# A change to a kernel

A Trainium2 kernel in Tile for eight cores. Each change is traced through the code before it is run; then its result is given, and at the end why.

## The inputs

From the reference program:

~~~python
D_MODEL = 1024
BATCH = 1
SEQ = 2048
DEPTH = 1
CHUNK = 64
POOL_WIDTH = D_MODEL // 2
POOL_GROUPS = 4
POOL_GROUP_DIM = POOL_WIDTH // POOL_GROUPS
POOL_WINDOWS = (2, 4, 8, 16)
CONV_WIDTH = D_MODEL // 2
CONV_K = 31
D_FF = 4 * D_MODEL
IN_COLS = POOL_WIDTH + 2 * CONV_WIDTH + 2 * D_MODEL
EPS = 1e-6
kernel_name = "hybrid_pool_conformer_conv_gated_block"
_drawn_inputs = setup_float32
def setup_float32(seed: int = 0) -> dict:
    key = jax.random.key(0)
    ks = jax.random.split(key, 20)
    L, D = DEPTH, D_MODEL
    nrm = lambda k, shape, fan_in: jax.random.normal(k, shape, jnp.float32) * (fan_in ** -0.5)
    gain = lambda k, shape: 1.0 + 0.05 * jax.random.normal(k, shape, jnp.float32)
    return {
        "x": jax.random.normal(ks[0], (BATCH, SEQ, D), jnp.float32),
        "norm_mix_pre": gain(ks[1], (L, D)),
        "w_in": nrm(ks[2], (L, D, IN_COLS), D),
        "pool_w": nrm(ks[3], (L, POOL_GROUPS, POOL_GROUP_DIM, POOL_GROUP_DIM), POOL_GROUP_DIM),
        "pool_scale": gain(ks[4], (L, POOL_WIDTH)),
        "w_pool_out": nrm(ks[5], (L, POOL_WIDTH, D), POOL_WIDTH),
        "conv_w": nrm(ks[6], (L, CONV_K, CONV_WIDTH), CONV_K),
        "conv_b": 0.02 * jax.random.normal(ks[7], (L, CONV_WIDTH), jnp.float32),
        "conv_ln_g": gain(ks[8], (L, CONV_WIDTH)),
        "conv_ln_b": 0.02 * jax.random.normal(ks[9], (L, CONV_WIDTH), jnp.float32),
        "w_conv_out": nrm(ks[10], (L, CONV_WIDTH, D), CONV_WIDTH),
        "w_o": nrm(ks[11], (L, D, D), D),
        "norm_mix_post": gain(ks[12], (L, D)),
        "norm_mlp_pre": gain(ks[13], (L, D)),
        "w_up": nrm(ks[14], (L, D, D_FF), D),
        "w_down": nrm(ks[15], (L, D_FF, D), D_FF),
        "norm_mlp_post": gain(ks[16], (L, D)),
    }
def setup_float32(seed=0):
    import zlib
    import numpy as np
    out = dict(_drawn_inputs(seed))
    spreads = {}
    factors = {'conv_b': 3.583, 'conv_ln_b': 6.818}
    for name, (base, spread) in spreads.items():
        noise = np.random.default_rng([zlib.crc32(name.encode()), seed]).standard_normal(out[name].shape)
        drawn = base * np.exp(spread * noise) if base else spread * noise
        out[name] = __import__('jax').numpy.asarray(drawn.astype(out[name].dtype))
    for name, factor in factors.items():
        out[name] = (out[name] * factor).astype(out[name].dtype)
    return out
def setup_inputs():
    return {k: jnp.asarray(v).astype(jnp.bfloat16) for k, v in setup_float32(0).items()}
~~~

## The kernel

This version passes the check below. Lines that stand in the diff are not repeated here, as marked.

~~~python
# ... lines 1 to 3 stand in the diff
BF = mybir.dt.bfloat16
F32 = mybir.dt.float32
ACT = mybir.ActivationFunctionType
ALU = mybir.AluOpType
D = 1024
S = 2048
R = 256
H = 32
# ... lines 12 to 26 stand in the diff
    out = outs[0]
    x = ins["x"]
    pid_s = nc.sync.partition_id()
# ... lines 30 to 46 stand in the diff
        def seq(name, shape, dt_):
            n = mybir.dt.size(dt_)
            for d_ in shape[1:]:
                n *= d_
            t = at(name, shape, dt_, eoff[0])
            eoff[0] += (n + 31) // 32 * 32
# ... lines 53 to 77 stand in the diff
            nc.sync.dma_start(out=t[:], in_=src)
            return t
# ... lines 80 to 143 stand in the diff
        v = seq("v", [128, 4, RH], BF)
# ... lines 145 to 175 stand in the diff
            wn = 2 << g
            tmp = sp.tile([128, 16], F32, name="ptmp")
            nc.gpsimd.tensor_tensor(tmp[:], cur[:, H:H + 16], cst[:, 1 + g * 16:17 + g * 16], ALU.mult)
# ... lines 179 to 313 stand in the diff
                inc = cc.remote_dma_broadcast_einops(every[:], res[:, rt, :], remote_sem=recv, repeat="R p f -> S p R f")
                cc.wait_inc(recv, inc, acquire=[every[:]])
            o = out[0, :, :].rearrange("(r t p) f -> t p r f", r=8, t=2)
            nc.sync.dma_start(out=o[rt], in_=every[:])
~~~

## The check

Each version is built for the chip and then run in the instruction-level simulator with its race detector on. The run must end, and the outputs must be finite and agree with the reference within bounds. A version can fail by a data race, a semaphore race, a deadlock, NaN or inf, wrong values, a read of memory that it has not written, or a refusal by the build. The simulator fills memory that was never written with NaN and refuses most reads of bytes that still belong to an earlier tile. Tile gives a tile its slot at its first write; tiles of one tag take their slots in the order in which the code first writes them, while other ready work may be reordered; a deadlock over slots is found when the kernel is built.

## Change 1, to the kernel above

~~~diff
--- before.py
+++ after.py
@@ -1,3 +1,4 @@
+import contextlib
 import numpy as np
 import concourse.bass as bass
 from concourse import mybir
@@ -12,15 +13,18 @@
 RH = R + H
 FF = 4096
 EPS = 1e-6
+KB = 1024
+VW = 284
 def input_shard_spec():
     return {}
 def _consts():
-    t = np.zeros((8, 128, 65), np.float32)
+    t = np.zeros((8, 128, 97), np.float32)
     for c in range(8):
         t[c, :, 0] = 0.0 if c == 0 else 1.0
         for g, w in enumerate((2, 4, 8, 16)):
             for i in range(16):
                 t[c, :, 1 + g * 16 + i] = 1.0 / min(c * R + i + 1, w)
+        t[c, :, 65:97] = np.tile(np.eye(32, dtype=np.float32), (4, 1))
     return t
 def kernel(tc, ins, outs):
     nc = tc.nc
@@ -30,17 +34,12 @@
     pid_a = nc.scalar.partition_id()
     cst_d = nc.inline_tensor(_consts(), name="cst_tab")
     idn_d = nc.inline_tensor(np.eye(128, dtype=np.float32), name="idn_tab")
-    import contextlib
     with contextlib.ExitStack() as ctx:
         cp = ctx.enter_context(tc.sbuf_pool(name="cp", bufs=1))
         sp = ctx.enter_context(tc.sbuf_pool(name="sp", bufs=2))
-        KB = 1024
         A0, B0, C0, D0, E0 = 0, 56 * KB, 72 * KB, 88 * KB, 136 * KB
         offs = {}
         def at(name, shape, dt_, off):
-            n = 1
-            for d_ in shape[1:]:
-                n *= d_
             offs[name] = off
             return cp.tile(shape, dt_, name=name, tag=name, offset=off)
         eoff = [E0]
@@ -53,25 +52,21 @@
             return t
         ps = ctx.enter_context(tc.psum_pool(name="ps", bufs=4))
         pn = ctx.enter_context(tc.psum_pool(name="pn", bufs=2))
+        def pst(name, dt_=F32):
+            return ps.tile([128, 512], dt_, name=name, tag="mm")
         xa = seq("xa", [128, 2, D], BF)
         xh = seq("xh", [H, D], BF)
+        cst = seq("cst", [128, 97], F32)
+        idf = seq("idf", [128, 128], F32)
+        idb = seq("idb", [128, 128], BF)
+        g1r = seq("g1r", [8, 128], BF)
+        nc.gpsimd.dma_start(out=idf[:], in_=idn_d[:, :])
         nc.sync.dma_start(out=xa[:, 0, :], in_=x[0, bass.ds(pid_s * R, 128), :])
-        nc.scalar.dma_start(out=xh[:], in_=x[0, bass.ds((pid_a * R + (S - H)) % S, H), :])
-        nc.sync.dma_start(out=xa[:, 1, :], in_=x[0, bass.ds(pid_s * R + 128, 128), :])
-        cst = seq("cst", [128, 65], F32)
+        nc.scalar.dma_start(out=xa[:, 1, :], in_=x[0, bass.ds(pid_a * R + 128, 128), :])
+        nc.gpsimd.dma_start(out=g1r[:], in_=ins["norm_mix_pre"][0, :].rearrange("(r p) -> r p", p=128))
+        nc.sync.dma_start(out=xh[:], in_=x[0, bass.ds((pid_s * R + (S - H)) % S, H), :])
         nc.scalar.dma_start(out=cst[:], in_=cst_d[bass.ds(pid_a, 1), :, :].rearrange("o p f -> (o p) f"))
-        idf = seq("idf", [128, 128], F32)
-        nc.gpsimd.dma_start(out=idf[:], in_=idn_d[:, :])
-        idb = seq("idb", [128, 128], BF)
-        nc.vector.tensor_copy(idb[:], idf[:])
-        vrow = seq("vrow", [32, 128], BF)
-        for nm, r0, n in (("norm_mix_pre", 0, 8), ("norm_mlp_pre", 8, 8), ("pool_scale", 16, 4),
-                          ("conv_b", 20, 4), ("conv_ln_g", 24, 4), ("conv_ln_b", 28, 4)):
-            nc.gpsimd.dma_start(out=vrow[r0:r0 + n, :], in_=ins[nm][0, :].rearrange("(r p) -> r p", p=128))
-        cwr = seq("cwr", [124, 128], BF)
-        nc.gpsimd.dma_start(out=cwr[:], in_=ins["conv_w"][0, :, :].rearrange("k (c p) -> (k c) p", p=128))
-        pw = seq("pw", [128, 4, 128], BF)
-        nc.gpsimd.dma_start(out=pw[:], in_=ins["pool_w"][0, :, :, :].rearrange("g c d -> c g d"))
+        nc.scalar.preload_act_table(ACT.Sigmoid)
         w_in = ins["w_in"][0, :, :].rearrange("(k p) n -> p k n", p=128)
         def wload(src, k, n, nm, off):
             t = at(nm, [128, k, n], BF, off)
@@ -80,64 +75,96 @@
         glu_w = []
         for c in range(2):
             t = at(f"wglu{c}", [128, 8, 2, 256], BF, A0 + 8 * KB * c)
-            for h in range(2):
+            for h in (1, 0):
                 nc.sync.dma_start(out=t[:, :, h, :], in_=w_in[:, :, 512 + h * 512 + c * 256: 512 + h * 512 + c * 256 + 256])
             glu_w.append(t)
+        cwr = seq("cwr", [128, 4, 32], BF)
+        nc.gpsimd.memset(cwr[:], 0.0)
+        cw = ins["conv_w"]
+        nc.gpsimd.dma_start(out=cwr[0:16, 1:4, :], in_=cw[0, 0:3, :].rearrange("j (G c) -> G j c", c=32))
+        for q in range(1, 8):
+            nc.gpsimd.dma_start(out=cwr[16 * q:16 * q + 16, :, :], in_=cw[0, 4 * q - 1:4 * q + 3, :].rearrange("j (G c) -> G j c", c=32))
+        vrow = seq("vrow", [24, 128], BF)
+        for nm, r0, n in (("pool_scale", 0, 4), ("conv_b", 4, 4), ("conv_ln_g", 8, 4), ("conv_ln_b", 12, 4), ("norm_mlp_pre", 16, 8)):
+            nc.scalar.dma_start(out=vrow[r0:r0 + n, :], in_=ins[nm][0, :].rearrange("(r p) -> r p", p=128))
         wpool = wload(w_in[:, :, 0:512], 8, 512, "wpool", A0 + 16 * KB)
-        wg = [wload(w_in[:, :, 1536 + 512 * i: 1536 + 512 * (i + 1)], 8, 512, f"wg{i}", A0 + (24 + 8 * i) * KB) for i in range(4)]
+        pw = seq("pw", [128, 4, 128], BF)
+        wg = [wload(w_in[:, :, 1536 + 512 * i: 1536 + 512 * (i + 1)], 8, 512, f"wg{i}", A0 + (24 + 8 * i) * KB) for i in range(2)]
+        nc.scalar.dma_start(out=pw[:], in_=ins["pool_w"][0, :, :, :].rearrange("g c d -> c g d"))
+        wg += [wload(w_in[:, :, 1536 + 512 * i: 1536 + 512 * (i + 1)], 8, 512, f"wg{i}", A0 + (24 + 8 * i) * KB) for i in range(2, 4)]
         wpo = wload(ins["w_pool_out"][0, :, :].rearrange("(k p) n -> p k n", p=128), 4, 1024, "wpo", B0)
         wco = wload(ins["w_conv_out"][0, :, :].rearrange("(k p) n -> p k n", p=128), 4, 1024, "wco", B0 + 8 * KB)
         w_o = ins["w_o"][0, :, :].rearrange("(k p) n -> p k n", p=128)
         wo = [wload(w_o[:, 4 * i:4 * i + 4, :], 4, 1024, f"wo{i}", C0 + 8 * KB * i) for i in range(2)]
         w_up = ins["w_up"][0, :, :].rearrange("(k p) n -> p k n", p=128)
-        wup = [wload(w_up[:, :, 512 * i:512 * (i + 1)], 8, 512, f"wup{i}", D0 + 8 * KB * i if i < 6 else A0 + 8 * KB * (i - 6)) for i in range(2)]
+        def load_up(i):
+            off = D0 + 8 * KB * i if i < 6 else A0 + 8 * KB * (i - 6)
+            return wload(w_up[:, :, 512 * i:512 * (i + 1)], 8, 512, f"wup{i}", off)
+        wup = [load_up(i) for i in range(5)]
         gpost = seq("gpost", [128, D], BF)
         nc.gpsimd.dma_start(out=gpost[:], in_=ins["norm_mix_post"][0:1, :].to_broadcast([128, D]))
         gmlp = seq("gmlp", [128, D], BF)
         nc.gpsimd.dma_start(out=gmlp[:], in_=ins["norm_mlp_post"][0:1, :].to_broadcast([128, D]))
-        mhalf = seq("mhalf", [128, 2], F32)
-        nc.gpsimd.memset(mhalf[:], -0.5)
         ones = seq("ones", [128, 128], BF)
-        nc.gpsimd.memset(ones[:], 1.0)
-        vT = seq("vT", [128, 32], F32)
-        pt = ps.tile([128, 512], BF, name="pt", tag="mm")
-        nc.tensor.transpose(pt[:, :32], vrow[:], idb[:32, :32])
-        nc.vector.tensor_copy(vT[:], pt[:, :32])
-        cwT = seq("cwT", [128, 124], F32)
-        pt2 = ps.tile([128, 512], BF, name="pt2", tag="mm")
-        nc.tensor.transpose(pt2[:, :124], cwr[:], idb[:124, :124])
-        nc.vector.tensor_copy(cwT[:], pt2[:, :124])
-        def rstd_of(ss, n, nm, np_=128, w=1):
-            ms = sp.tile([128, 2], F32, name=nm + "_ms", tag="ms")
-            nc.vector.tensor_scalar(ms[:np_, :w], ss, 1.0 / n, EPS, ALU.mult, ALU.add)
-            rs = sp.tile([128, 2], F32, name=nm + "_rs", tag="rs")
-            nc.gpsimd.tensor_tensor(rs[:np_, :w], ms[:np_, :w], mhalf[:np_, :w], ALU.pow)
+        nc.vector.memset(ones[:], 1.0)
+        mhalf = seq("mhalf", [128, 256], F32)
+        nc.vector.memset(mhalf[:], -0.5)
+        onf = seq("onf", [128, 128], F32)
+        nc.vector.memset(onf[:], 1.0)
+        warm = at("warm", [128, 512], BF, D0 + 40 * KB)
+        nc.vector.memset(warm[:], 0.0)
+        nc.vector.tensor_copy(idb[:], idf[:])
+        pw0 = pst("pwarm")
+        for i in range(14):
+            nc.tensor.matmul(pw0[:], lhsT=ones[:], rhs=warm[:], start=True, stop=True)
+        def pow_half(dst, src, w):
+            nc.gpsimd.tensor_tensor(dst, src, mhalf[:src.shape[0], :w], ALU.pow)
+        def small(nm):
+            return sp.tile([128, 1], F32, name=nm, tag=nm)
+        hT = seq("hT", [128, 8, RH], BF)
+        dgs = [seq(f"dg{i}", [128, 128], BF) for i in range(3)]
+        g1T = seq("g1T", [128, 8], F32)
+        ptg = pst("ptg", BF)
+        nc.tensor.transpose(ptg[:, :8], g1r[:], idb[:8, :8])
+        ss = [small(f"ss{i}") for i in range(4)]
+        junk = sp.tile([128, D], BF, name="junk", tag="junk", bufs=1)
+        nc.scalar.activation(junk[:], xa[:, 1, :], ACT.Square, accum_out=ss[1][:])
+        junk = sp.tile([128, D], BF, name="junk", tag="junk", bufs=1)
+        nc.vector.tensor_tensor_reduce(junk[:], xa[:, 0, :], xa[:, 0, :], 1.0, 0.0, ALU.mult, ALU.add, ss[0][:])
+        junk = sp.tile([128, D], BF, name="junk", tag="junk", bufs=1)
+        nc.scalar.activation(junk[:H, :512], xh[:, 512:], ACT.Square, accum_out=ss[3][:H, :])
+        def diag_of(i, n):
+            ms = small(f"ms{i}")
+            nc.vector.tensor_scalar(ms[:n, :], ss[i][:n, :], 1.0 / D, EPS, ALU.mult, ALU.add)
+            rs = small(f"rs{i}")
+            pow_half(rs[:n, :], ms[:n, :], 1)
             return rs
-        hT = seq("hT", [128, 8, RH], BF)
-        parts = [(xh[:, :], H, 0), (xa[:, 0, :], 128, H), (xa[:, 1, :], 128, H + 128)]
-        diags = []
-        for i, (xt, n, c0) in enumerate(parts):
-            ss = sp.tile([128, 1], F32, name=f"ss{i}")
-            junk = sp.tile([128, D], BF, name=f"junk{i}", tag="junk", bufs=1)
-            if i == 1:
-                nc.vector.tensor_tensor_reduce(junk[:n, :], xt, xt, 1.0, 0.0, ALU.mult, ALU.add, ss[:n, :])
+        rs0 = diag_of(0, 128)
+        nc.vector.tensor_scalar(dgs[0][:], idb[:], rs0[:], None, ALU.mult)
+        rs1 = diag_of(1, 128)
+        nc.vector.tensor_scalar(dgs[1][:], idb[:], rs1[:], None, ALU.mult)
+        junk = sp.tile([128, D], BF, name="junk", tag="junk", bufs=1)
+        nc.vector.tensor_tensor_reduce(junk[:H, :512], xh[:, :512], xh[:, :512], 1.0, 0.0, ALU.mult, ALU.add, ss[2][:H, :])
+        nc.vector.tensor_tensor(ss[2][:H, :], ss[2][:H, :], ss[3][:H, :], ALU.add)
+        rs2_ = diag_of(2, H)
+        nc.vector.tensor_scalar(dgs[2][:H, :H], idb[:H, :H], rs2_[:H, :], cst[:H, 0:1], ALU.mult, ALU.mult)
+        nc.vector.tensor_copy(g1T[:], ptg[:, :8])
+        pTs = []
+        for k in range(8):
+            if k % 4 == 0:
+                pTa = pn.tile([128, D], F32, name="pTa", tag="nat")
+                pTs += [pTa[:, 0:512], pTa[:, 512:1024]]
+            elif k % 4 > 1:
+                pTs.append(pst("pT")[:])
+        for k in range(8):
+            for i in (0, 1):
+                nc.tensor.matmul(pTs[k][:, H + 128 * i:H + 128 * i + 128], lhsT=xa[:, i, k * 128:(k + 1) * 128], rhs=dgs[i][:], start=True, stop=True)
+        for k in range(8):
+            nc.tensor.matmul(pTs[k][:, 0:H], lhsT=xh[:, k * 128:(k + 1) * 128], rhs=dgs[2][:H, :H], start=True, stop=True)
+            if k % 2 == 0:
+                nc.vector.tensor_scalar(hT[:, k, :], pTs[k][:, :RH], g1T[:, k:k + 1], None, ALU.mult)
             else:
-                nc.scalar.activation(junk[:n, :], xt, ACT.Square, accum_out=ss[:n, :])
-            rs = rstd_of(ss[:n, :], D, f"n1_{i}", n)
-            dg = seq(f"dg{i}", [128, 128], BF)
-            if i == 0:
-                nc.vector.tensor_scalar(dg[:n, :n], idb[:n, :n], rs[:n, 0:1], cst[:n, 0:1], ALU.mult, ALU.mult)
-            else:
-                nc.vector.tensor_scalar(dg[:n, :n], idb[:n, :n], rs[:n, 0:1], None, ALU.mult)
-            diags.append(dg)
-        for k in range(8):
-            p = ps.tile([128, 512], F32, name="pT", tag="mm")
-            for i, (xt, n, c0) in enumerate(parts):
-                nc.tensor.matmul(p[:, c0:c0 + n], lhsT=xt[:, k * 128:(k + 1) * 128], rhs=diags[i][:n, :n], start=True, stop=True)
-            if k % 2 == 0:
-                nc.vector.tensor_scalar(hT[:, k, :], p[:, :RH], vT[:, k:k + 1], None, ALU.mult)
-            else:
-                nc.scalar.activation(hT[:, k, :], p[:, :RH], ACT.Copy, scale=vT[:, k:k + 1])
+                nc.scalar.activation(hT[:, k, :], pTs[k][:, :RH], ACT.Copy, scale=g1T[:, k:k + 1])
         def mm(p, w, rhs, nk):
             for k in range(nk):
                 nc.tensor.matmul(p, lhsT=w(k), rhs=rhs(k), start=(k == 0), stop=(k == nk - 1))
@@ -145,31 +172,48 @@
         for ct in range(4):
             w = glu_w[ct // 2]
             cs = slice((ct % 2) * 128, (ct % 2) * 128 + 128)
-            pg = ps.tile([128, 512], F32, name="pg", tag="mm")
+            pg = pst("pg")
             mm(pg[:, :RH], lambda k: w[:, k, 1, cs], lambda k: hT[:, k, :], 8)
-            sg = sp.tile([128, RH], BF, name="sg")
+            sg = sp.tile([128, RH], BF, name="sg", tag="bh", bufs=4)
             nc.scalar.activation(sg[:], pg[:, :RH], ACT.Sigmoid)
-            pa = ps.tile([128, 512], F32, name="pa", tag="mm")
+            pa = pst("pa")
             mm(pa[:, :RH], lambda k: w[:, k, 0, cs], lambda k: hT[:, k, :], 8)
             nc.vector.tensor_tensor(v[:, ct, :], pa[:, :RH], sg[:], ALU.mult)
-        dgs = [at(f"dgs{i}", [128, 31, 128], BF, D0 + (16 + 8 * i) * KB) for i in range(4)]
-        for ct in range(4):
-            for k in range(31):
-                j = k * 4 + ct
-                if k % 2:
-                    nc.gpsimd.tensor_scalar(dgs[ct][:, k, :], idb[:], cwT[:, j:j + 1], None, ALU.mult)
+        vT = seq("vT", [128, 24], F32)
+        pt = pst("pt", BF)
+        nc.tensor.transpose(pt[:, :24], vrow[:], idb[:24, :24])
+        nc.tensor.transpose(pt[:, 128:256], cwr[:].rearrange("p j c -> p (j c)"), idb[:])
+        nc.vector.tensor_copy(vT[:], pt[:, :24])
+        wq = seq("wq", [128, 128], BF)
+        nc.vector.tensor_copy(wq[:], pt[:, 128:256])
+        msk = seq("msk", [128, 32], BF)
+        nc.vector.tensor_copy(msk[:], cst[:, 65:97])
+        vs = seq("vs", [128, 4, R], BF)
+        V = seq("V", [128, 4, 4, VW], BF)
+        sga = seq("sga", [128, 8, R], BF)
+        sgb = seq("sgb", [128, 8, R], BF)
+        wst = at("wst", [128, 128, 32], BF, D0 + 40 * KB)
+        for h in range(4):
+            hs = slice(32 * h, 32 * h + 32)
+            nc.gpsimd.tensor_tensor(wst[:, hs, :], msk[:, None, :].to_broadcast([128, 32, 32]),
+                                    wq[:, hs, None].to_broadcast([128, 32, 32]), ALU.mult)
+        for g in range(4):
+            for j in range(4):
+                o_, i_ = V[32 * j:32 * j + 32, g, :, :], v[32 * g:32 * g + 32, :, 1 + j:1 + j + VW]
+                if j == 3:
+                    nc.scalar.copy(o_, i_)
                 else:
-                    nc.vector.tensor_scalar(dgs[ct][:, k, :], idb[:], cwT[:, j:j + 1], None, ALU.mult)
+                    nc.vector.tensor_copy(o_, i_)
         pooled = seq("pooled", [128, 4, R], BF)
         for g in range(4):
-            pu = ps.tile([128, 512], F32, name="pu", tag="mm")
+            pu = pst("pu")
             mm(pu[:, :RH], lambda k: wpool[:, k, g * 128:(g + 1) * 128], lambda k: hT[:, k, :], 8)
-            u = sp.tile([128, RH], F32, name="u")
+            u = sp.tile([128, RH], F32, name="u", tag="f1k", bufs=6)
             nc.scalar.copy(u[:], pu[:, :RH])
             cur, lo = u, 0
             for j in range(g + 1):
                 sh = 1 << j
-                nxt = sp.tile([128, RH], F32, name=f"ws{j}", tag="ws")
+                nxt = sp.tile([128, RH], F32, name=f"ws{j}", tag="f1k", bufs=6)
                 lo += sh
                 nc.gpsimd.tensor_tensor(nxt[:, lo:], cur[:, lo:], cur[:, lo - sh:RH - sh], ALU.add)
                 cur = nxt
@@ -179,135 +223,178 @@
             nc.gpsimd.tensor_tensor(pooled[:, g, 0:16], tmp[:], u[:, H:H + 16], ALU.subtract)
             nc.vector.scalar_tensor_tensor(pooled[:, g, 16:], cur[:, H + 16:], 1.0 / wn, u[:, H + 16:], ALU.mult, ALU.subtract)
         mixed = seq("mixed", [128, 4, R], BF)
-        vc = seq("vc", [128, 4, R], F32)
         vcb = seq("vcb", [128, 4, R], BF)
         vsq = seq("vsq", [128, 4, R], BF)
-        sga = seq("sga", [128, 8, R], BF)
-        sgb = seq("sgb", [128, 8, R], BF)
         def gates(dst, half, ts):
             for t in ts:
-                pgt = ps.tile([128, 512], F32, name="pgt", tag="mm")
+                pgt = pst("pgt")
                 w = wg[half * 2 + t // 4]
                 mm(pgt[:, :R], lambda k: w[:, k, (t % 4) * 128:(t % 4) * 128 + 128], lambda k: hT[:, k, H:], 8)
                 nc.scalar.activation(dst[:, t, :], pgt[:, :R], ACT.Sigmoid)
         gates(sga, 0, range(8))
         for ct in range(4):
-            pc = ps.tile([128, 512], F32, name="pc", tag="mm")
-            for k in range(31):
-                nc.tensor.matmul(pc[:, :R], lhsT=dgs[ct][:, k, :], rhs=v[:, ct, 2 + k:2 + k + R], start=(k == 0), stop=(k == 30))
-            nc.vector.tensor_scalar(vc[:, ct, :], pc[:, :R], vT[:, 20 + ct:21 + ct], None, ALU.add)
-            nc.vector.tensor_copy(vcb[:, ct, :], vc[:, ct, :])
-            nc.scalar.activation(vsq[:, ct, :], vc[:, ct, :], ACT.Square)
+            pc = pst("pc")
+            for q in range(8):
+                for g in range(4):
+                    nc.tensor.matmul(pc[32 * g:32 * g + 32, :R], lhsT=wst[:, q * 16 + ct * 4 + g, :], rhs=V[:, g, ct, 4 * q:4 * q + R],
+                                     start=(q == 0), stop=(q == 7), tile_position=(0, 32 * g))
+            nc.scalar.activation(vsq[:, ct, :], pc[:, :R], ACT.Square, bias=vT[:, 4 + ct:5 + ct])
+            nc.vector.tensor_scalar(vcb[:, ct, :], pc[:, :R], vT[:, 4 + ct:5 + ct], None, ALU.add)
         for g in range(4):
-            pm = ps.tile([128, 512], F32, name="pm", tag="mm")
+            pm = pst("pm")
             nc.tensor.matmul(pm[:, :R], lhsT=pw[:, g, :], rhs=pooled[:, g, :], start=True, stop=True)
-            nc.scalar.activation(mixed[:, g, :], pm[:, :R], ACT.Copy, scale=vT[:, 16 + g:17 + g])
-        mA = seq("mA", [128, 8, R], BF)
-        for t in range(8):
-            pA = ps.tile([128, 512], F32, name="pA", tag="mm")
-            mm(pA[:, :R], lambda k: wpo[:, k, t * 128:(t + 1) * 128], lambda k: mixed[:, k, :], 4)
-            nc.vector.tensor_tensor(mA[:, t, :], pA[:, :R], sga[:, t, :], ALU.mult)
-        wup += [wload(w_up[:, :, 512 * i:512 * (i + 1)], 8, 512, f"wup{i}", D0 + 8 * KB * i if i < 6 else A0 + 8 * KB * (i - 6)) for i in range(2, 8)]
-        st = ps.tile([128, 512], F32, name="st", tag="mm")
-        for rt in range(2):
-            rs_ = slice(rt * 128, rt * 128 + 128)
-            for ct in range(4):
-                nc.tensor.matmul(st[:, rt:rt + 1], lhsT=vcb[:, ct, rs_], rhs=ones[:, 0:1], start=(ct == 0), stop=(ct == 3))
-            for ct in range(4):
-                nc.tensor.matmul(st[:, 2 + rt:3 + rt], lhsT=vsq[:, ct, rs_], rhs=ones[:, 0:1], start=(ct == 0), stop=(ct == 3))
+            nc.scalar.activation(mixed[:, g, :], pm[:, :R], ACT.Copy, scale=vT[:, g:g + 1])
+        st = pst("st")
+        for ct in range(4):
+            nc.tensor.matmul(st[:, 0:R], lhsT=ones[:], rhs=vcb[:, ct, :], start=(ct == 0), stop=(ct == 3))
+        for ct in range(4):
+            nc.tensor.matmul(st[:, R:2 * R], lhsT=ones[:], rhs=vsq[:, ct, :], start=(ct == 0), stop=(ct == 3))
+        mu = seq("mu", [128, R], F32)
+        lrs = seq("lrs", [128, R], F32)
+        var = sp.tile([128, R], F32, name="var", tag="f1k", bufs=6)
+        nc.scalar.activation(var[:], st[:, 0:R], ACT.Square, scale=1.0 / 512)
+        nc.vector.tensor_scalar(mu[:], st[:, 0:R], 1.0 / 512, None, ALU.mult)
+        nc.vector.scalar_tensor_tensor(var[:], st[:, R:2 * R], 1.0 / 512, var[:], ALU.mult, ALU.subtract)
+        nc.vector.tensor_scalar(var[:], var[:], 0.0, EPS, ALU.max, ALU.add)
+        pow_half(lrs[:], var[:], R)
         gates(sgb, 1, range(8))
-        mu = seq("mu", [128, 2], F32)
-        nc.vector.tensor_scalar(mu[:], st[:, 0:2], 1.0 / 512, None, ALU.mult)
-        mu2 = seq("mu2", [128, 2], F32)
-        nc.vector.tensor_tensor(mu2[:], mu[:], mu[:], ALU.mult)
-        var = seq("var", [128, 2], F32)
-        nc.vector.scalar_tensor_tensor(var[:], st[:, 2:4], 1.0 / 512, mu2[:], ALU.mult, ALU.subtract)
-        nc.vector.tensor_scalar(var[:], var[:], 0.0, EPS, ALU.max, ALU.add)
-        lrs = seq("lrs", [128, 2], F32)
-        nc.gpsimd.tensor_tensor(lrs[:], var[:], mhalf[:], ALU.pow)
-        lmr = seq("lmr", [128, 2], F32)
-        nc.vector.tensor_tensor(lmr[:], mu[:], lrs[:], ALU.mult)
-        onf = seq("onf", [128, 128], F32)
-        nc.gpsimd.memset(onf[:], 1.0)
-        pb = ps.tile([128, 512], F32, name="pb", tag="mm")
-        bc = seq("bc", [128, 512], F32)
-        for q, src in ((0, lrs), (1, lmr)):
-            for rt in range(2):
-                df = sp.tile([128, 128], F32, name="df")
-                nc.vector.tensor_scalar(df[:], idf[:], src[:, rt:rt + 1], None, ALU.mult)
-                nc.tensor.matmul(pb[:, q * 256 + rt * 128: q * 256 + rt * 128 + 128], lhsT=onf[:], rhs=df[:], start=True, stop=True)
-        nc.vector.tensor_copy(bc[:], pb[:])
-        vs = seq("vs", [128, 4, R], BF)
-        for ct in range(4):
-            t1 = sp.tile([128, R], F32, name="ln1", tag="ln")
-            t2 = t3 = t1
-            nc.vector.tensor_tensor(t1[:], vc[:, ct, :], bc[:, 0:256], ALU.mult)
-            nc.vector.tensor_tensor(t2[:], t1[:], bc[:, 256:512], ALU.subtract)
-            nc.vector.tensor_scalar(t3[:], t2[:], vT[:, 24 + ct:25 + ct], vT[:, 28 + ct:29 + ct], ALU.mult, ALU.add)
-            t4 = sp.tile([128, R], BF, name="ln4")
-            nc.scalar.activation(t4[:], t3[:], ACT.Sigmoid)
-            nc.vector.tensor_tensor(vs[:, ct, :], t3[:], t4[:], ALU.mult)
+        cen = []
+        for ct in range(4):
+            t1 = sp.tile([128, R], F32, name="cen", tag="f1k", bufs=6)
+            nc.vector.tensor_tensor(t1[:], vcb[:, ct, :], mu[:], ALU.subtract)
+            cen.append(t1)
+        for ct in range(4):
+            yl = sp.tile([128, R], BF, name="yl", tag="bh", bufs=4)
+            nc.vector.tensor_tensor(yl[:], cen[ct][:], lrs[:], ALU.mult)
+            t4 = sp.tile([128, R], BF, name="ln4", tag="bh", bufs=4)
+            nc.scalar.activation(t4[:], yl[:], ACT.Sigmoid, scale=vT[:, 8 + ct:9 + ct], bias=vT[:, 12 + ct:13 + ct])
+            nc.vector.tensor_scalar(yl[:], yl[:], vT[:, 8 + ct:9 + ct], vT[:, 12 + ct:13 + ct], ALU.mult, ALU.add)
+            nc.vector.tensor_tensor(vs[:, ct, :], yl[:], t4[:], ALU.mult)
+        wup += [load_up(i) for i in range(5, 8)]
         mg = seq("mg", [128, 8, R], BF)
         for t in range(8):
-            pB = ps.tile([128, 512], F32, name="pB", tag="mm")
+            pA = pst("pA")
+            mm(pA[:, :R], lambda k: wpo[:, k, t * 128:(t + 1) * 128], lambda k: mixed[:, k, :], 4)
+            nc.vector.tensor_tensor(mg[:, t, :], pA[:, :R], sga[:, t, :], ALU.mult)
+        for t in range(8):
+            pB = pst("pB")
             mm(pB[:, :R], lambda k: wco[:, k, t * 128:(t + 1) * 128], lambda k: vs[:, k, :], 4)
-            t5 = sp.tile([128, R], BF, name="mb")
+            t5 = sp.tile([128, R], BF, name="mb", tag="bh", bufs=4)
             nc.vector.tensor_tensor(t5[:], pB[:, :R], sgb[:, t, :], ALU.mult)
-            nc.vector.tensor_tensor(mg[:, t, :], t5[:], mA[:, t, :], ALU.add)
-        x1 = at("x1", [128, 2, D], F32, offs["vc"])
+            nc.vector.tensor_tensor(mg[:, t, :], t5[:], mg[:, t, :], ALU.add)
+        w_dn = ins["w_down"][0, :, :].rearrange("(k p) n -> p k n", p=128)
+        wdn = [wload(w_dn[:, 4 * i:4 * i + 4, :], 4, 1024, f"wdn{i}", [A0 + 16 * KB, A0 + 24 * KB, A0 + 32 * KB, A0 + 40 * KB, A0 + 48 * KB, B0, B0 + 8 * KB][i]) for i in range(7)]
+        x1 = at("x1", [128, 2, D], F32, offs["pooled"])
+        x1b = at("x1b", [128, 2, D], BF, offs["v"])
         h2T = at("h2T", [128, 8, R], BF, offs["hT"])
-        for rt in range(2):
+        bc2 = seq("bc2", [128, R], F32)
+        ups = at("ups", [128, 32, R], BF, offs["V"])
+        rs_o = [None, None]
+        def mean_sq(sa, sb, nm):
+            ms = small(nm)
+            nc.vector.tensor_scalar(sa[:], sa[:], 1.0 / D, EPS, ALU.mult, ALU.add)
+            nc.vector.tensor_scalar(ms[:], sb[:], 1.0 / D, sa[:], ALU.mult, ALU.add)
+            rs = sp.tile([128, 1], F32, name=nm + "r", tag=nm + "r")
+            pow_half(rs[:], ms[:], 1)
+            return rs
+        def oproj(rt):
             po = pn.tile([128, D], F32, name="po", tag="nat")
-            for h in range(2):
+            sq = [small("ssa"), small("ssb")]
+            for h in range(2):
+                hs = slice(h * 512, h * 512 + 512)
                 for k in range(8):
-                    nc.tensor.matmul(po[:, h * 512:(h + 1) * 512], lhsT=mg[:, k, rt * 128:(rt + 1) * 128],
-                                     rhs=wo[k // 4][:, k % 4, h * 512:(h + 1) * 512], start=(k == 0), stop=(k == 7))
-            ss = sp.tile([128, 1], F32, name="sso")
-            junk = sp.tile([128, D], BF, name="junko", tag="junk", bufs=1)
-            nc.scalar.activation(junk[:], po[:], ACT.Square, accum_out=ss[:])
-            rs = rstd_of(ss[:], D, "n2")
-            nc.vector.scalar_tensor_tensor(x1[:, rt, :], po[:], rs[:, 0:1], gpost[:], ALU.mult, ALU.mult)
-            nc.gpsimd.tensor_tensor(x1[:, rt, :], x1[:, rt, :], xa[:, rt, :], ALU.add)
-            ss2 = sp.tile([128, 1], F32, name="ss2")
-            junk = sp.tile([128, D], BF, name="junkp", tag="junk", bufs=1)
-            nc.scalar.activation(junk[:], x1[:, rt, :], ACT.Square, accum_out=ss2[:])
-            rs2 = rstd_of(ss2[:], D, "n3")
-            h2 = sp.tile([128, D], BF, name="h2")
-            nc.vector.tensor_scalar(h2[:], x1[:, rt, :], rs2[:, 0:1], None, ALU.mult)
-            for k2 in range(2):
+                    nc.tensor.matmul(po[:, hs], lhsT=mg[:, k, rt * 128:(rt + 1) * 128], rhs=wo[k // 4][:, k % 4, hs], start=(k == 0), stop=(k == 7))
+                jk = sp.tile([128, D], BF, name="junk", tag="junk", bufs=1)
+                nc.scalar.activation(jk[:, :512], po[:, hs], ACT.Square, accum_out=sq[h][:])
+                nc.vector.tensor_tensor(x1[:, rt, hs], po[:, hs], gpost[:, hs], ALU.mult)
+            rs_o[rt] = mean_sq(sq[0], sq[1], f"mso{rt}")
+            for h in range(2):
+                hs = slice(h * 512, h * 512 + 512)
+                nc.vector.scalar_tensor_tensor(x1b[:, rt, hs], x1[:, rt, hs], rs_o[rt][:], xa[:, rt, hs], ALU.mult, ALU.add)
+        def trans(rt):
+            for h in range(2):
                 p = ps.tile([128, 4, 128], BF, name="p2T", tag="mm")
                 for k in range(4):
-                    nc.tensor.transpose(p[:, k, :], h2[:, (k2 * 4 + k) * 128:(k2 * 4 + k + 1) * 128], idb[:])
-                for k in range(4):
-                    kk = k2 * 4 + k
-                    if k % 2:
-                        nc.scalar.activation(h2T[:, kk, rt * 128:(rt + 1) * 128], p[:, k, :], ACT.Copy, scale=vT[:, 8 + kk:9 + kk])
-                    else:
-                        nc.vector.tensor_scalar(h2T[:, kk, rt * 128:(rt + 1) * 128], p[:, k, :], vT[:, 8 + kk:9 + kk], None, ALU.mult)
-        w_dn = ins["w_down"][0, :, :].rearrange("(k p) n -> p k n", p=128)
-        wdn = [wload(w_dn[:, 4 * i:4 * i + 4, :], 4, 1024, f"wdn{i}", [A0 + 16 * KB, A0 + 24 * KB, A0 + 32 * KB, A0 + 40 * KB, A0 + 48 * KB, B0, B0 + 8 * KB, C0][i]) for i in range(8)]
-        ups = [at(f"up{i}", [128, 16, R], BF, offs["sga"] + 8 * KB * i) for i in range(2)]
-        for f in range(32):
-            pf = ps.tile([128, 512], F32, name="pf", tag="mm")
+                    nc.tensor.transpose(p[:, k, :], x1b[:, rt, (h * 4 + k) * 128:(h * 4 + k + 1) * 128], idb[:])
+                if h == 0:
+                    nc.vector.tensor_tensor(h2T[:, 0:4, rt * 128:(rt + 1) * 128], p[:], vT[:, 16:20, None].to_broadcast([128, 4, 128]), ALU.mult)
+                else:
+                    for k in range(4, 8):
+                        nc.scalar.activation(h2T[:, k, rt * 128:(rt + 1) * 128], p[:, k - 4, :], ACT.Copy, scale=vT[:, 16 + k:17 + k])
+        def norm2(rt):
+            jk = sp.tile([128, D], BF, name="junk", tag="junk", bufs=1)
+            s2 = small("s2")
+            nc.scalar.activation(jk[:], x1b[:, rt, :], ACT.Square, accum_out=s2[:])
+            m2 = small("m2")
+            nc.vector.tensor_scalar(m2[:], s2[:], 1.0 / D, EPS, ALU.mult, ALU.add)
+            r2 = small("r2")
+            pow_half(r2[:], m2[:], 1)
+            df = sp.tile([128, 128], F32, name="df")
+            nc.vector.tensor_scalar(df[:], idf[:], r2[:], None, ALU.mult)
+            return df
+        def bcast2(rt, df):
+            pb = pst("pb")
+            nc.tensor.matmul(pb[:, :128], lhsT=onf[:], rhs=df[:], start=True, stop=True)
+            nc.vector.tensor_copy(bc2[:, rt * 128:(rt + 1) * 128], pb[:, :128])
+        def up_mm(p, f, rs_):
             w = wup[f // 4]
-            mm(pf[:, :R], lambda k: w[:, k, (f % 4) * 128:(f % 4) * 128 + 128], lambda k: h2T[:, k, :], 8)
-            rl = sp.tile([128, R], F32, name="rl", tag="ln")
-            nc.scalar.activation(rl[:], pf[:, :R], ACT.Relu)
-            nc.vector.tensor_tensor(ups[f // 16][:, f % 16, :], rl[:], rl[:], ALU.mult)
-        res = at("res", [128, 2, D], BF, offs["pooled"])
+            mm(p, lambda k: w[:, k, (f % 4) * 128:(f % 4) * 128 + 128], lambda k: h2T[:, k, rs_], 8)
+        def up_half(rt):
+            pu8 = pn.tile([128, D], F32, name="pu8", tag="nat")
+            return pu8
+        def up_half_mm(rt, pu8, fs):
+            for f in fs:
+                up_mm(pu8[:, f * 128:(f + 1) * 128], f, slice(rt * 128, rt * 128 + 128))
+        def up_half_evac(rt, pu8):
+            for h in range(2):
+                t = at(f"rl8{rt}{h}", [128, 4, 128], F32, offs["mg"] + 2 * KB * h)
+                nc.vector.scalar_tensor_tensor(t[:], pu8[:, h * 512:(h + 1) * 512].rearrange("p (f r) -> p f r", f=4), 0.0,
+                                               bc2[:, None, rt * 128:(rt + 1) * 128].to_broadcast([128, 4, 128]), ALU.max, ALU.mult)
+                nc.scalar.activation(ups[:, h * 4:h * 4 + 4, rt * 128:(rt + 1) * 128], t[:], ACT.Square)
+        oproj(0)
+        oproj(1)
+        trans(0)
+        df0 = norm2(0)
+        u0 = up_half(0)
+        up_half_mm(0, u0, range(0, 6))
+        bcast2(0, df0)
+        up_half_mm(0, u0, range(6, 8))
+        trans(1)
+        up_half_evac(0, u0)
+        df1 = norm2(1)
+        u1 = up_half(1)
+        up_half_mm(1, u1, range(0, 6))
+        bcast2(1, df1)
+        up_half_mm(1, u1, range(6, 8))
+        up_half_evac(1, u1)
+        wdn.append(wload(w_dn[:, 28:32, :], 4, 1024, "wdn7", C0))
+        for f in range(8, 32):
+            pf = pst("pf")
+            up_mm(pf[:, :R], f, slice(0, R))
+            rl = sp.tile([128, R], F32, name="rl", tag="f1k", bufs=6)
+            nc.vector.scalar_tensor_tensor(rl[:], pf[:, :R], 0.0, bc2[:], ALU.max, ALU.mult)
+            nc.scalar.activation(ups[:, f, :], rl[:], ACT.Square)
+            if f in (12, 16):
+                rt = (f - 12) // 4
+                nc.vector.scalar_tensor_tensor(x1[:, rt, :], x1[:, rt, :], rs_o[rt][:], xa[:, rt, :], ALU.mult, ALU.add)
+        assert eoff[0] <= 208 * KB - 15 * KB, eoff[0] / KB
+        res = at("res", [128, 2, D], BF, offs["mg"])
         everys = [at(f"every{i}", [128, 8, D], BF, D0 + 16 * KB * i) for i in range(2)]
         for rt in range(2):
             pd = pn.tile([128, D], F32, name="pd", tag="nat")
-            for k in range(32):
-                for h in range(2):
-                    nc.tensor.matmul(pd[:, h * 512:(h + 1) * 512], lhsT=ups[k // 16][:, k % 16, rt * 128:(rt + 1) * 128],
-                                     rhs=wdn[k // 4][:, k % 4, h * 512:(h + 1) * 512], start=(k == 0), stop=(k == 31))
-            ss = sp.tile([128, 1], F32, name="ssd")
-            junk = sp.tile([128, D], BF, name="junkd", tag="junk", bufs=1)
-            nc.scalar.activation(junk[:], pd[:], ACT.Square, accum_out=ss[:])
-            rs = rstd_of(ss[:], D, "n4")
-            nc.vector.scalar_tensor_tensor(pd[:], pd[:], rs[:, 0:1], gmlp[:], ALU.mult, ALU.mult)
-            nc.vector.tensor_tensor(res[:, rt, :], pd[:], x1[:, rt, :], ALU.add)
+            sq = [small("ssa"), small("ssb")]
+            fg = at(f"fg{rt}", [128, D], F32, offs["hT"])
+            for h in range(2):
+                hs = slice(h * 512, h * 512 + 512)
+                for k in range(32):
+                    nc.tensor.matmul(pd[:, hs], lhsT=ups[:, k, rt * 128:(rt + 1) * 128], rhs=wdn[k // 4][:, k % 4, hs], start=(k == 0), stop=(k == 31))
+                jk = sp.tile([128, D], BF, name="junk", tag="junk", bufs=1)
+                nc.scalar.activation(jk[:, :512], pd[:, hs], ACT.Square, accum_out=sq[h][:])
+                nc.vector.tensor_tensor(fg[:, hs], pd[:, hs], gmlp[:, hs], ALU.mult)
+            rs = mean_sq(sq[0], sq[1], f"msd{rt}")
+            for h in range(2):
+                hs = slice(h * 512, h * 512 + 512)
+                nc.vector.scalar_tensor_tensor(res[:, rt, hs], fg[:, hs], rs[:], x1[:, rt, hs], ALU.mult, ALU.add)
             every = everys[rt]
             with tc.collective(replica_groups=[list(range(8))], shared_outs=[every[:]], sems=1) as cc:
                 (recv,) = cc.sems
~~~

### Trace

1. Hunks in order.
   - Header: `KB`, `VW = 284`; the constant table widens from 65 to 97 columns, with a tiled 32×32 identity in 65:97.
   - Pools: `pst` wraps tag "mm" (4 banks); the local KB and the unused count go.
   - Loads: reordered; `cst` 97 wide, new `g1r`, `cwr` [128,4,32], `vrow` [24,128]; five `wup` loads early.
   - Front: `mhalf` 256 wide, `warm` at D0+40 KB, norm 1 split over engines, `pTs` over "mm" and "nat".
   - Conv: `vT`, `wq`, `msk`, `vs`, `V`, `sga`, `sgb` placed after `v`; `wst` at D0+40 KB; pooling scratch on tag "f1k".
   - LayerNorm: sums through `ones`, full-width `mu` and `lrs`.
   - Tail: `x1` over `pooled`, `x1b` over `v`, `h2T` over `hT`, `ups` over `V`, `rl8` and `res` over `mg`, `fg` over `hT`.

2. Conv taps. The old tap k used `v[:, ct, 2 + k:2 + k + R]`. Now band j of V starts at 1+j and the matmul at 4q, so column 1+j+4q means k = 4q+j−1. `cw[0, 4 * q - 1:4 * q + 3]` loads exactly that for q = 1..7; for q = 0, j = 1..3 takes taps 0..2 and j = 0 stays at the memset zero. The last V slice ends at 28+256 = 284, and the last v slice at 4+284 = 288. After the transpose, `wq` has rows (j,c) and columns 16q+G; `q * 16 + ct * 4 + g` picks G = 4ct+g. The mapping is right.

3. Could the four conv groups in one bank clear each other? Outputs are `pc[32 * g:32 * g + 32, :R]`, one quadrant each, with 32 output columns. The Trainium skill's page "PSUM — Partial Sum Buffer" makes the zero region bank × written quadrants, so `start=(q == 0)` for g = 1 leaves g = 0's bits alone. All use row tile 0, so the ban on different row tiles in one bank does not apply.

4. PSUM slots in the first transpose. "mm" first writes: pwarm, ptg, then pT for k = 2, 3, 6, 7. The last two need pwarm and ptg released: pwarm ends with its fourteenth matmul, and ptg with `nc.vector.tensor_copy(g1T[:], ptg[:, :8])`, which needs no pT matmul. "nat" holds two pTa tiles of two banks. The total of 8 banks fits, with no cycle here.

5. `junk`, bufs=1: first writes go ACT (ss1), DVE (ss0), ACT (ss3), DVE (ss2), each needing only the previous one finished. `ss[2]` and `ss[3]` cover columns 0:512 and 512:1024 of `xh`, added before `diag_of(2, H)`. Values match the old sum.

6. The assert is close, so add the bytes of E. xa 4096, xh 2048, cst 416, idf 512, idb 256, g1r 256, cwr 256, vrow 256, pw 1024, gpost 2048, gmlp 2048, ones 256, mhalf 1024, onf 512 give 15008. hT 4608, dg 768, g1T 32 give 20416. v 2304, vT 96, wq 256, msk 64, vs 2048, V 9088, sga and sgb 8192 give 42464. pooled, mixed, vcb, vsq 8192, mu and lrs 2048, mg 4096, bc2 1024 give 57824. The limit is 193 KB − 136 KB = 58368, so it holds by 544 bytes. Scratch: f1k 6×1152, bh 4×576, junk 2048, df 1024, ptmp 128, about 23 small tags × 64; about 13.9 KB, inside 15 KB.

7. Overlays of weights. `warm` is last read by the warm matmuls, before `wst`; `wst` is last read by conv, before `load_up(5)`. wup6 and wup7 land on the GLU weights, long read. wdn0..6 follow the pB loop, which ends use of wpo and wco; wdn7 over wo0 follows both `oproj` calls. Each old tile's readers come earlier in the code.

8. Overlays in E. `x1` is 2×1024×4 = 8192 bytes over pooled+mixed+vcb+vsq, exactly 8192; all are last read by the pA loop or earlier. `ups` is 16384 bytes over V 9088 + sga 4096 + sgb 4096 = 17280, read out by the pB loop. `h2T` 4096 fits in hT 4608.

9. `x1b = at("x1b", [128, 2, D], BF, offs["v"])` needs 2×1024×2 = 4096 bytes. `v` is 4×288×2 = 2304. What follows v? After the GLU loop the next call is `vT = seq("vT", [128, 24], F32)`, hence vT occupies v+2304 to v+2400; wq runs to 2656, msk to 2720, vs to 4768. So x1b covers vT, wq, msk and most of vs.

10. Are the covered tiles dead? wq and msk end at the `wst` product, vs at the pB loop. vT is not dead: `trans` reads `vT[:, 16:20, None]` and `scale=vT[:, 16 + k:17 + k]`, the norm_mlp_pre gains. In x1b, bytes 2304–2400 are elements 128..175 of row tile 1, written by `oproj(1)`, while `trans(0)` and `trans(1)` come later in the code.

11. What follows for placement? x1b is one tile, and takes its bytes at its first write, in `oproj(0)`. Those bytes become free only when vT's last reader is through. That reader is the ACT copy in `trans(1)`, which reads p, the transpose of `x1b[:, rt, ...]`, which needs x1b written. x1b's first write waits for vT's release, and vT's release waits for x1b: a closed loop, independent of timing and found when the kernel is built. If placement did not wait, the `trans` reads of vT would meet bytes owned by x1b.

12. Remaining tail. The 0.0 max then multiply by a positive rstd, then Square, equals the squared relu of the normalised value. `rl8` over mg follows both `oproj` calls; "nat" cycles po, po, u0, u1, pd, pd, each evacuated. `bc2` is filled before each evacuation. No second fault appears.

13. Ranking: the vT/x1b overlap is certain on every schedule. Met first is the cycle over the bytes at build; a refused read of vT is the lesser alternative, since overlays elsewhere in the kernel rely on the old tile being released first. The forecast is a deadlock.

Verdict before the run: it deadlocks (chance of passing: 4 in 100).

### Result

The version deadlocked.

~~~text
concourse.bass_interp.DeadlockException: Deadlock detected!
Tile every0_1532 (needed by I-1616, InstRemoteDMABroadcastHostgenTriggerAnt from kernel.py::399) is waiting for a slot of tag 'every0' (without tag= or offset=, a tile's tag is its name) of pool 'cp' (bufs=1); live tiles on the bytes of that tag's free slots: wup0_165, wup1_167.
Tile x1b_975 (needed by I-1009, InstTensorScalarPtr from kernel.py::313) is waiting for a slot of tag 'x1b' (without tag= or offset=, a tile's tag is its name) of pool 'cp' (bufs=1); live tiles on the bytes of that tag's free slots: vT_362.
If tiles on the same bytes must be live at the same time, give one of them other bytes, for example with offset= or a larger ring window.
Core 0, ins I-1044, InstMatmult from kernel.py::318 deadlocked waiting for instruction I-1009, InstTensorScalarPtr from kernel.py::313 to complete in instruction I-1044
Core 0, ins I-1045, InstMatmult from kernel.py::318 deadlocked waiting for instruction I-1009, InstTensorScalarPtr from kernel.py::313 to complete in instruction I-1045
Core 0, ins I-1045, InstMatmult from kernel.py::318 deadlocked waiting for instruction I-1044, InstMatmult from kernel.py::318 to start in instruction I-1045
Core 0, ins I-1046, InstMatmult from kernel.py::318 deadlocked waiting for instruction I-1044, InstMatmult from kernel.py::318 to start in instruction I-1046
Core 0, ins I-1047, InstMatmult from kernel.py::318 deadlocked waiting for instructi
~~~

## Trying a fix

Steps 9 to 11 found it: x1b_975, needed by I-1009, finds vT_362 live on its bytes. The wait of every0_1532 for wup0_165 and wup1_167 is downstream, since their matmuls need x1b. The printed message is cut. Placing vT before v frees the overlay.

~~~diff
--- before.py
+++ after.py
@@ -125,4 +125,5 @@
         dgs = [seq(f"dg{i}", [128, 128], BF) for i in range(3)]
         g1T = seq("g1T", [128, 8], F32)
+        vT = seq("vT", [128, 24], F32)
         ptg = pst("ptg", BF)
         nc.tensor.transpose(ptg[:, :8], g1r[:], idb[:8, :8])
@@ -180,5 +181,4 @@
             mm(pa[:, :RH], lambda k: w[:, k, 0, cs], lambda k: hT[:, k, :], 8)
             nc.vector.tensor_tensor(v[:, ct, :], pa[:, :RH], sg[:], ALU.mult)
-        vT = seq("vT", [128, 24], F32)
         pt = pst("pt", BF)
         nc.tensor.transpose(pt[:, :24], vrow[:], idb[:24, :24])
~~~

After the move x1b's 4096 bytes cover v 2304, wq 256, msk 64 and 1472 of vs, all dead before oproj(0). vT lies beyond hT's 4608 bytes, so h2T and fg, 4096 each, miss it. The total of E stays 57824 under 58368, and V and its overlay ups move down together. A hidden fault in the tail, or values outside the bounds through the bfloat16 yl and x1b, remains possible; a pass is likely. Chance of passing: 85 in 100.

The patched version passed the check.

The run confirms that the build ends and the check passes; the patched version was not run on a chip. The patch cures the fault for the check by moving an allotment, adds no order and gives up nothing of the change. The forecast's "V and its overlay ups move down together" is false: vT's 96 bytes stay ahead of V, so V and ups keep their offsets, and v with its overlay x1b moves up by 96.

## Why change 1 failed

The deciding rule is in the code and the message: a tile placed at an offset waits until no live tile holds its bytes, so an overlay may not cover an earlier-written tile if any reader of that tile depends on the overlay itself. Before the change no tile was laid over `vT`: `x1` went over `vc`, `h2T` over `hT`, and the second transposes read `h2`, a pool tile with bytes of its own.

On a chip. The build stops while the instructions are being ordered, so no program exists and nothing reaches a chip.

The trace in hindsight. The forecast was right, and by the real cause. Step 9 formed the sum that decides it, and steps 10 and 11 named the late reads of vT and closed the loop. Step 3's "32 output columns" is a slip: `pc[32 * g:32 * g + 32, :R]` is 32 output partitions by 256 columns, and its argument by quadrant stands. Step 6's scratch is 13888 bytes, which is 13.6 in the kernel's KB of 1024, still inside 15. Step 11 left open whether placement waits or a refused read follows; the message settles that it waits. The other overlays in steps 7 and 8 have their old readers finished earlier in the code, and the patched version keeps them.

To carry over. When a tile is laid over an earlier one by `offs[...]`, list every tile on its bytes that is first written before it, neighbours that it spills onto included, and check that no reader of those tiles depends on the new tile.
